# A change to a kernel

A Trainium2 kernel in raw Bass. Each change is traced through the code before it is run; then its result is given, and at the end why.

## The inputs

From the reference program:

~~~python
D_MODEL = 2048
BATCH = 1
SEQ = 256
DEPTH = 1
DEC_BATCH = 8
DEC_SEQ = 8
PAST_LEN = 256
PAGE_SIZE = 128
N_HEADS = 16
HEAD_DIM = D_MODEL // N_HEADS
KV_HEADS = 4
Q_PER_KV = N_HEADS // KV_HEADS
IDX_HEADS = 16
IDX_DIM = 64
TOPK_MAX = 256
Q_BLOCK = 64
N_BUCKETS = 32
MAX_DISTANCE = 128
HG_EXPAND = 128
HG_HEADS = D_MODEL // HG_EXPAND
HG_DK = HG_EXPAND
HG_DV = D_MODEL // HG_HEADS
HG_CHUNK = 32
MEM_LEN = 256
X_HEADS = 4
X_HEAD_DIM = D_MODEL // X_HEADS
D_FF = 11 * D_MODEL // 4
CONV_W = 3
EPS = 1e-6
A_WIDTH = N_HEADS * HEAD_DIM
KV_WIDTH = KV_HEADS * HEAD_DIM
B_WIDTH = HG_HEADS * HG_DV
HG_KWIDTH = HG_HEADS * HG_DK
MERGE_WIDTH = A_WIDTH
MIX_SIZES = (A_WIDTH, KV_WIDTH, KV_WIDTH, IDX_HEADS * IDX_DIM, IDX_HEADS, IDX_DIM,
             HG_KWIDTH, HG_KWIDTH, B_WIDTH, B_WIDTH, MERGE_WIDTH, MERGE_WIDTH)
MIX_WIDTH = sum(MIX_SIZES)
kernel_name = 'hybrid_dsa_hgrn2_memxattn_convffn_step'
~~~

The reference program's inputs, by name, type and shape:

~~~text
x_prompt: float32 [1, 256, 2048]
x_sample: float32 [8, 8, 2048]
mem_prompt: float32 [1, 256, 2048]
cache_k: float32 [1, 20, 128, 4, 128]
cache_v: float32 [1, 20, 128, 4, 128]
cache_idx_k: float32 [1, 20, 128, 64]
cache_mem_k: float32 [1, 8, 256, 4, 512]
cache_mem_v: float32 [1, 8, 256, 4, 512]
state_hgrn: float32 [1, 8, 16, 128, 128]
state_conv: float32 [1, 8, 2, 5632]
page_table: int32 [8, 2]
rel_bias: float32 [32, 16]
hg_lb: float32 [2, 2048]
g_pre_mix: float32 [1, 2048]
w_in: float32 [1, 2048, 16464]
hg_norm: float32 [1, 2048]
w_out: float32 [1, 2048, 2048]
g_post_mix: float32 [1, 2048]
g_pre_x: float32 [1, 2048]
g_mem: float32 [1, 2048]
w_xq: float32 [1, 2048, 2048]
w_xk: float32 [1, 2048, 2048]
w_xv: float32 [1, 2048, 2048]
w_xo: float32 [1, 2048, 2048]
g_post_x: float32 [1, 2048]
g_pre_ffn: float32 [1, 2048]
w_up: float32 [1, 2048, 11264]
conv_w: float32 [1, 3, 5632]
conv_b: float32 [1, 5632]
w_down: float32 [1, 5632, 2048]
g_post_ffn: float32 [1, 2048]
~~~

## The kernel

This version passes the check below. Parts that the changes do not touch are left out, as marked.

~~~python
import math
from contextlib import ExitStack
import numpy as np
import concourse.bass as bass
from concourse import mybir
FP32 = mybir.dt.float32
FP32R = mybir.dt.float32r
I32 = mybir.dt.int32
ALU = mybir.AluOpType
ACT = mybir.ActivationFunctionType
AX = mybir.AxisListType
P = 128
D = 2048
KD = D // P
# ... lines 15 to 17 left out
T = SEQ + NS
# ... lines 19 to 33 left out
LVS = 3
# ... lines 35 to 37 left out
EPS = 1e-6
# ... lines 39 to 100 left out
class Steps:
    def __init__(self, eng, sem):
        self.eng, self.sem, self.base, self.n = eng, sem, 0, 0
    def did(self, ins):
        ins.then_inc(self.sem, 1)
        self.n += 1
    def sync(self):
        self.eng.wait_ge(self.sem, self.base + self.n)
    def then(self, ins):
        self.did(ins)
        self.sync()
# ... lines 112 to 117 left out
def hybrid_layer(nc, A, O, const_dram):
    ctx = ExitStack()
    with ctx:
        def sem(name):
            return ctx.enter_context(nc.semaphore(name))
# ... lines 123 to 126 left out
        hT = ctx.enter_context(nc.sbuf_tensor("h", [P, KD, T], FP32))[:]
# ... lines 128 to 130 left out
        psum = ctx.enter_context(nc.psum_tensor("psum", [P, 8 * 512], FP32))
# ... lines 132 to 152 left out
        def bank(i, n=1):
            return psum[:, 512 * i:512 * (i + n)]
# ... lines 155 to 158 left out
        ident, ones = const("ident"), const("ones")
# ... lines 160 to 167 left out
        small = take(64)
        sqacc = take(T)
        rstd = take(T)
        var = take(T)
        ntmp = take(T)
        SQ_AT = top[0]
        sqbuf = take(2, T)
# ... lines 175 to 177 left out
        G_PRE_MIX, G_HG, G_POST_MIX, G_PRE_X, G_MEM, G_POST_X, G_PRE_FFN, G_POST_FFN = \
# ... lines 179 to 281 left out
        kx = take(2, 2, D)
        assert top[0] <= SPLIT_AT
        kx_slot = [kx[:, 0], kx[:, 1],
                   hT.rearrange("p a b -> p (a b)")[:, 0:2 * D].rearrange("p (m d) -> p m d", m=2)]
# ... lines 286 to 301 left out
        top[0] = BASE + 3 * D
# ... lines 303 to 311 left out
        y_hi = [alias("y_high0", arena_at + 4 * X_AT, DOWN_K, T)] + [alias(f"y_high{j}", arena_at + 4 * (top[0] + (j - 1) * part), DOWN_K, T) for j in range(1, R)]
        y_lo = [alias(f"y_low{j}", arena_at + 4 * (BASE + j * part), DOWN_K, T) for j in range(R)]
# ... lines 314 to 323 left out
        y_rows = take(3, D)
        S = {n: sem(n) for n in """
            xT_saved xT_back rows_loaded0 rows_loaded1 rows_loaded2 rows_loaded3 ident_loaded xh_saved const_loaded
            par_loaded pages_loaded wik_loaded ikpage_loaded rel_loaded slab_used bank_free act_step dve_step small_in
            small_out sumsq_done setup_mm setup_evac x_T x_evac rows_act h_ready m_T m_evac ik_mm ik_evac idx_zero
            iw_evac idx_mm idx_free page_T page_evac dup_ready iqs_ready sidx_mm sidx_relu sidx_sum selected out_T
            out_evac out_sent memo_sent bias_stored bias_loaded bm_ready s_mm s_read s_max s_exp s_prob p_T p_evac
            pv_mm o_rows o_evac k_loaded0 k_loaded1 v_loaded0 v_loaded1 kt_T kt_evac b_staged f_gate gate_log gate_sum
            gate_ready f_ready logf_ready d_ready e_ready qk_ready a_mm aT_ready ke_T keN_ready s1_mm s1_ready st_mm
            vm_ready o_mm osq_ready ss_mm v_ready r_seed st_ready state_sent head_done pcol_ready sold_loaded0
            sold_loaded1 sq_added n_sum n_mm n_var n_seed n_t n_x n_sq slab_hi slab_lo in_hi in_lo h_low half_low v_T
            v_evac side_high side_low y_high y_low kx_loaded0 kx_loaded1 kx_loaded2 kx_T kx_edve kx_eact qm_zero
            qm_ready sx_mm sx_max sx_exp sx_prob sx_pevac px_max px_exp px_prob px_T px_evac vx_mm vx_evac ox_evac
            ox_T x_parked x_fetched conv_loaded conv_T conv_evac ctx_ready c_ready g_ready y_done cn_T cn_evac xo_T
            xo_edve xo_eact final_sent
            """.split()}
        N = type("Semaphores", (), S)
        slab_ready = [sem(f"slab{j}_ready") for j in range(R)]
        k_loaded, v_loaded = [N.k_loaded0, N.k_loaded1], [N.v_loaded0, N.v_loaded1]
        sold_loaded = [N.sold_loaded0, N.sold_loaded1]
        rows_loaded = [N.rows_loaded0, N.rows_loaded1, N.rows_loaded2, N.rows_loaded3]
        kx_loaded = [N.kx_loaded0, N.kx_loaded1, N.kx_loaded2]
# ... lines 346 to 358 left out
        B_OUT = B_HG + 6 * NHG
        B_XQ, B_XO = B_OUT + KD, B_OUT + 2 * KD
        B_UP = B_XO + KD
        B_DOWN = B_UP + 2 * FT
        B_END = B_DOWN + R * KD
        IN_FIRST, IN_OUT = 0, 4
        IN_XQ = IN_OUT + 4
        IN_XO = IN_XQ + KD
        IN_UP = IN_XO + 4
        FREE = 0
# ... lines 369 to 371 left out
        X_S = float(512) ** -0.5
# ... lines 373 to 395 left out
        def _(sp):
# ... lines 397 to 400 left out
            def slab(s, j, src):
# ... lines 402 to 475 left out
            sp.dma_start(xT, xt_dram).then_inc(N.x_fetched, 16)
            sp.wait_ge(N.cn_evac, 11)
            sp.dma_start(O["new_conv_prompt"][0, 0], x_out[0:2, :]).then_inc(N.final_sent, 16)
            sp.dma_start(O["new_conv_sample"][0].rearrange("b j f -> (b j) f"), x_out[2:18, :])\
              .then_inc(N.final_sent, 16)
            for q in range(4):
                c = slice(q * 512, (q + 1) * 512)
                sp.wait_ge(N.xo_eact, 3 * q + 3 - (q == 3))
                if q == 3:
                    sp.wait_ge(N.xo_edve, 1)
                sp.dma_start(O["y_prompt"][0].rearrange("(m p) d -> p m d", p=P)[:, :, c], y_rows[:, 0:2, c])\
                  .then_inc(N.final_sent, 16)
                sp.dma_start(O["y_sample"].rearrange("b t d -> (b t) d")[:, c], y_rows[0:NS, 2, c]).then_inc(N.final_sent, 16)
            sp.wait_ge(N.final_sent, 160)
        @block.tensor
        def _(pe):
            mm, tr = nc.tensor.matmul, nc.tensor.transpose
            def three_products(j, n, lo, split, count, b=None, chunks=False):
                out = bank(j % 2 if b is None else b)[:, 0:T]
                pe.wait_ge(N.slab_hi, n)
# ... lines 496 to 502 left out
                pe.wait_ge(N.slab_lo, n)
# ... lines 504 to 506 left out
            def by_chunks(s0, tiles, lo, hi_ready, lo_ready, between=None):
                n0 = s0 - B_SPLIT
                def high_part(j, q):
                    if j == 0:
                        hi_ready(q)
                    if q == 0:
                        pe.wait_ge(N.slab_hi, n0 + j + 1)
                        pe.wait_ge(N.slab_lo, n0 + j + 1)
# ... lines 515 to 517 left out
                def low_part(j, q):
                    if j == 0:
                        lo_ready(q)
                    for k in range(4 * q, 4 * q + 4):
                        last = mm(bank(j)[:, 0:T], w_hi[:, j, k, :], lo[:, k, :], start=False, stop=k == KD - 1)
                    if q == 3:
                        last.then_inc(N.slab_used, 1)
                pe.wait_ge(N.bank_free, s0 + FREE)
                for q in range(4):
                    high_part(0, q)
                    if q and tiles > 1:
                        high_part(1, q - 1)
                    if q:
                        low_part(0, q - 1)
                    if q > 1 and tiles > 1:
                        low_part(1, q - 2)
                    if between is not None and q > 1:
# ... lines 535 to 545 stand in the diff
            def next_tiles(s0, lo, split, count):
                for j in range(2, R):
                    three_products(j, s0 - B_SPLIT + j + 1, lo, split, count, b=4 + j).then_inc(N.slab_used, 1)
            def project_split(s0, tiles, lo, split, count):
                by_chunks(s0, 2, lo, chunk_waits(N.in_hi, IN_OUT if s0 == B_OUT else IN_XO), chunk_waits(split, count - 4))
                next_tiles(s0, lo, split, count)
                with pe.Fori(1, tiles // R) as it:
                    for j in range(R):
                        pe.wait_ge(N.bank_free, it * R + s0 + j + FREE - 1)
# ... lines 555 to 574 left out
            pe.wait_ge(N.small_in, 3)
            for m, (t0, rows) in enumerate(TOK):
                last = mm(bank(1)[:, t0:t0 + rows], ones[0:rows], diag[0:rows, m, 0:rows], start=True, stop=True)
            last.then_inc(N.setup_mm, 1)
            rows_T(2)
            for n in range(2):
                pe.wait_ge(slab_ready[n], 16)
                for k in range(KD):
                    if n == 0:
                        pe.wait_ge(N.h_ready, k + 1)
                    last = mm(bank(n)[:, 0:T], ring[:, n, k, :], hT[:, k, :], start=k == 0, stop=k == KD - 1)
                last.then_inc(N.slab_used, 1)
            def tile(n):
                pe.wait_ge(N.bank_free, n - 1)
                pe.wait_ge(N.in_hi, IN_FIRST + 4)
                three_products(n % R, n - B_SPLIT + 1, h_lo, N.in_lo, IN_FIRST + 4, chunks=n == 2).then_inc(N.slab_used, 1)
# ... lines 591 to 600 left out
            def index_keys():
                pe.wait_ge(N.side_low, 1)
# ... lines 603 to 815 left out
            def head(it, e, last_head=False):
# ... lines 817 to 841 left out
                pe.wait_ge(N.bank_free, it * 12 + B_HG + 6 * e + 3 + FREE)
                for m, (t0, rows) in enumerate(TOK):
                    last = tr(bank(7)[0:rows, m * P:(m + 1) * P], vf[:, t0:t0 + rows], ident)
                last.then_inc(N.v_T, 1)
# ... lines 846 to 857 left out
                pe.wait_ge(N.v_evac, KVH + k1)
# ... lines 859 to 893 left out
                mm(bank(7)[:, 0:T], ones, osq, start=True, stop=True).then_inc(N.ss_mm, 1)
            by_chunks(B_HG, 1, h_lo, lambda q: pe.wait_ge(rows_loaded[q], 32), lambda q: None)
            with pe.Fori(0, NHG // 2 - 1) as it:
                head(it, 0)
# ... lines 898 to 905 stand in the diff
                    mm(bank(j)[:, 0:T], w_hi[:, j, f, :], x_hi[:, f, :], start=f == 0, stop=False)
                def low_weights(j, f, stop=False):
# ... lines 908 to 912 left out
                pe.wait_ge(N.bank_free, s0 + FREE)
                pe.wait_ge(N.slab_hi, n0 + 2)
                pe.wait_ge(N.slab_lo, n0 + 1)
                for q in range(4):
                    for f in range(4 * q, 4 * q + 4):
                        pe.wait_ge(N.in_hi, in_hi + f + 1)
                        high(0, f)
                        low_weights(0, f)
                    if q:
                        pe.wait_ge(N.h_low, KD * i + 4 * q)
                        low_rows(0, q - 1)
                    else:
                        pe.wait_ge(N.half_low, i + 1)
# ... lines 926 to 931 left out
                pe.wait_ge(N.h_low, KD * (i + 1))
                low_rows(0, 3, stop=True).then_inc(N.slab_used, 1)
                low_rows(1, 3)
                pe.wait_ge(N.slab_lo, n0 + 2)
# ... lines 936 to 938 left out
                three_products(2, n0 + 3, h_lo, N.h_low, KD * (i + 1), b=6).then_inc(N.slab_used, 1)
                pe.wait_ge(N.n_sum, i + 1)
                mm(bank(3)[:, 0:T], ones, zq[:, 0], start=True, stop=True).then_inc(N.n_mm, 1)
                three_products(3, n0 + 4, h_lo, N.h_low, KD * (i + 1), b=7).then_inc(N.slab_used, 1)
                with pe.Fori(1, tiles // R) as it:
                    for j in range(R):
# ... lines 945 to 952 stand in the diff
                i, dt = c // XD, c % XD
                slot, loaded = kx_item(i)
                if dt == 0:
                    pe.wait_ge(kx_loaded[slot], loaded)
                if c >= 3:
                    pe.wait_ge(N.kx_edve, chunk_before(c))
                    pe.wait_ge(N.kx_eact, chunk_before(c))
# ... lines 960 to 964 left out
                last.then_inc(N.kx_T, 1)
            def chunk_scores(c):
                b, dt = c // XD, c % XD
                pe.wait_ge(N.kx_edve, c + 1)
                pe.wait_ge(N.kx_eact, c + 1)
# ... lines 970 to 981 left out
                last.then_inc(N.sx_mm, 1)
            chunk_T(0)
            chunk_T(1)
            pe.wait_ge(N.qm_ready, DB)
            for c in range(K_CHUNKS):
# ... lines 987 to 989 left out
                if c == XD * DB + 1:
                    pe.wait_ge(N.sx_prob, 2)
# ... lines 992 to 994 left out
                    last.then_inc(N.px_T, 1)
            def sample_values(b):
# ... lines 997 to 1004 left out
                last.then_inc(N.vx_mm, 1)
            def prompt_values(x):
                if x >= 2:
                    pe.wait_ge(N.px_evac, x - 1)
# ... lines 1009 to 1012 left out
                last.then_inc(N.px_T, 1)
                pe.wait_ge(N.px_evac, x + 1)
                for dt in range(XD):
                    n = x * XD + dt
                    if n >= 2:
                        pe.wait_ge(N.vx_evac, n - 1)
# ... lines 1019 to 1021 left out
                    last.then_inc(N.vx_mm, 1)
            def values_T(g):
                pe.wait_ge(N.ox_evac, g + 1)
                for dt in range(XD):
                    last = tr(bank(2 + g)[:, dt * P:(dt + 1) * P], oS[:, g, dt * P:(dt + 1) * P], ident)
                last.then_inc(N.ox_T, 1)
            pe.wait_ge(N.sx_pevac, DB)
            sample_values(0)
            sample_values(1)
            pe.wait_ge(N.px_prob, 2)
# ... lines 1032 to 1035 left out
            values_T(0)
            sample_values(6)
            sample_values(7)
# ... lines 1039 to 1046 stand in the diff
                          ident[0:16, 0:16])
            last.then_inc(N.conv_T, 1)
            first_tiles(B_UP, 1, IN_UP, 2 * FT)
            pe.wait_ge(N.y_done, FT)
            with pe.Fori(0, KD // 2) as it:
                for e in range(2):
                    pe.wait_ge(N.bank_free, it * 2 + B_DOWN + e + FREE - 1)
                    for j in range(R):
                        pe.wait_ge(N.slab_lo, it * 8 + B_DOWN - B_SPLIT + 4 * e + j + 1)
                        for k in range(DOWN_K):
                            if k == 0:
                                pe.wait_ge(N.y_low, Y_PARTS[j])
                            if j == 1 and k == Y_CUT:
                                pe.wait_ge(N.y_low, Y_PARTS[j] + 1)
                            wh = wd_hi[:, j % 2, k, :]
                            mm(bank(e)[:, 0:T], wh, y_hi[j][:, k, :], start=j == 0 and k == 0, stop=False)
                            mm(bank(e)[:, 0:T], wh, y_lo[j][:, k, :], start=False, stop=False)
                            last = mm(bank(e)[:, 0:T], w_lo[:, j, k, :], y_hi[j][:, k, :], start=False,
# ... lines 1065 to 1071 stand in the diff
                    pe.wait_ge(N.cn_evac, g - 1)
                last = tr(bank(4 + g % 2)[0:18, c * P:(c + 1) * P], conv_new[:, f, :], ident)
                if c == 3:
                    last.then_inc(N.cn_T, 1)
            for i in range(12):
                q, m = i // 3, i % 3
                t0, rows = TOK[m]
                pe.wait_ge(N.n_x, 8 + q + 1)
                if i >= 4:
                    pe.wait_ge(N.xo_eact, i - 3)
                for c in range(4):
                    last = tr(bank(OUT_BANKS[i % 4])[0:rows, c * P:(c + 1) * P], xT[:, 4 * q + c, t0:t0 + rows], ident)
                last.then_inc(N.xo_T, 1)
        @block.vector
        def _(dve):
            V = nc.vector
            st = Steps(dve, N.dve_step)
            def refine(r, v, tmp):
                st.then(V.tensor_tensor(tmp, r, r, ALU.mult))
# ... lines 1091 to 1102 stand in the diff
                V.tensor_copy(xT[:, 4 * q:4 * q + 4, m * P:(m + 1) * P], bank(2 + i % 6).rearrange("p (c t) -> p c t", c=4))\
                    .then_inc(N.x_evac, 1)
            for i in range(6):
                rows_evac(i)
            dve.wait_ge(N.sumsq_done, 3)
            V.tensor_scalar(small[:, 8:11], small[:, 0:3], 1.0 / D, EPS, ALU.mult, ALU.add).then_inc(N.small_in, 1)
# ... lines 1109 to 1111 left out
            dve.wait_ge(N.small_in, 2)
            st.then(refine(small[:, 24:27], small[:, 8:11], small[:, 32:35]))
            dve.wait_ge(N.ident_loaded, 16)
            for m in range(3):
                last = V.tensor_scalar(diag[:, m], ident, small[:, 24 + m:25 + m], None, ALU.mult)
            last.then_inc(N.small_in, 1)
# ... lines 1118 to 1122 left out
            st.then(V.tensor_copy(rstd, bank(1)[:, 0:T]))
            dve.wait_ge(N.setup_evac, 1)
            dve.wait_ge(N.x_evac, 8)
            for f in range(KD):
                dve.wait_ge(N.rows_act, f // 4 + 1)
                V.scalar_tensor_tensor(hT[:, f], xT[:, f], G_PRE_MIX[:, f:f + 1], rstd, ALU.mult, ALU.mult)\
# ... lines 1129 to 1133 left out
            for q in range(4):
                c = slice(4 * q, 4 * q + 4)
                dve.wait_ge(N.in_hi, IN_FIRST + q + 1)
                V.tensor_tensor(h_lo[:, c], hT[:, c], x_hi[:, c].bitcast(FP32), ALU.subtract).then_inc(N.in_lo, 1)
            low(4)
            l0, l1 = par[:, 1, 0:16], par[:, 1, 16:32]
            t0_, t1_, t2_, t3_ = [sqbuf[:, 0, 16 * i:16 * i + 16] for i in range(4)]
            st.then(V.tensor_tensor(t0_, l0, l1, ALU.max))
            st.then(V.tensor_tensor(t1_, l0, t0_, ALU.subtract))
            V.tensor_tensor(t2_, l1, t0_, ALU.subtract).then_inc(N.small_in, 1)
# ... lines 1144 to 1153 left out
            st.did(V.tensor_scalar(head_par[:, :, 1], head_par[:, :, 0], -1.0, 1.0, ALU.mult, ALU.add))
            st.did(V.tensor_copy(head_par[:, :, 2], G_HG))
# ... lines 1156 to 1160 left out
            V.tensor_scalar(small[:, 11:13], small[:, 3:5], 1.0 / D, EPS, ALU.mult, ALU.add).then_inc(N.small_in, 1)
            dve.wait_ge(N.side_high, 1)
# ... lines 1163 to 1341 left out
            def head(it, e, last_head=False):
# ... lines 1343 to 1350 left out
                for l in range(LV):
                    w, half = (T if l < LVS else SEQ), 2 ** l
# ... lines 1353 to 1394 left out
                st.did(V.scalar_tensor_tensor(s2, s1, eb[:, SEQ - 1:SEQ], bank(5)[:, 0:P], ALU.mult, ALU.add))
# ... lines 1396 to 1404 left out
                V.tensor_scalar(osq, bank(7)[:, 0:T], 1.0 / P, EPS, ALU.mult, ALU.add).then_inc(N.v_ready, 1)
# ... lines 1406 to 1409 left out
                st.then(refine(o_r, osq, ntmp))
# ... lines 1411 to 1428 left out
            head(NHG // 2 - 1, 0)
            head(NHG // 2 - 1, 1, last_head=True)
# ... lines 1431 to 1443 stand in the diff
                if half == 0:
                    dve.wait_ge(N.slab_hi, n - B_SPLIT + 1)
                V.tensor_tensor(w_lo[:, j, c], ring[:, j, c], w_hi[:, j % 2, c].bitcast(FP32), ALU.subtract)\
# ... lines 1447 to 1462 stand in the diff
                    V.tensor_tensor(chunk(xT, q), chunk(xT, q), chunk(hT, q), ALU.add).then_inc(N.n_x, 1)
                def low_rows(q):
                    dve.wait_ge(N.n_x, 4 * i + q + 1)
                    for f in range(4 * q, 4 * q + 4):
                        dve.wait_ge(N.in_hi, in_hi + f + 1)
                        V.scalar_tensor_tensor(h_lo[:, f], xT[:, f], g_pre[:, f:f + 1], x_hi[:, f].bitcast(FP32),
                                               ALU.mult, ALU.subtract).then_inc(N.h_low, 1)
                add(0)
                add(1)
                low_rows(0)
                add(2)
                low_rows(1)
                add(3)
# ... lines 1476 to 1492 stand in the diff
                    dve.wait_ge(N.sx_mm, c - 2)
                V.tensor_copy(kxT[:, c % 3, 0:2].rearrange("p a b -> p (a b)"), bank(chunk_bank(c))).then_inc(N.kx_edve, 1)
            def sample_max(g):
                dve.wait_ge(N.sx_mm, 16 * (g + 1))
                st.then(V.tensor_reduce(smx2[:, 8, g:g + 1], bank(g)[:, 0:MEM], AX.X, ALU.max, negate=True))
                V.tensor_scalar(smx2[:, 8, 2 + g:3 + g], smx2[:, 8, g:g + 1], X_S, None, ALU.mult).then_inc(N.sx_max, 1)
            def sample_normalise(g):
                dve.wait_ge(N.sx_exp, g + 1)
                st.then(V.reciprocal(smx2[:, 9, 2 + g:3 + g], smx2[:, 9, g:g + 1]))
                V.tensor_scalar(px[:, g], px[:, g], smx2[:, 9, 2 + g:3 + g], None, ALU.mult).then_inc(N.sx_prob, 1)
            for n in range(KD):
                dve.wait_ge(N.slab_used, B_XQ + n + 1)
                V.tensor_tensor(qx[:, n], bank(n % 2 if n not in (2, 3) else 4 + n)[:, 0:T], rstd, ALU.mult)\
                    .then_inc(N.bank_free, 1)
                if 2 <= n < KD - 2:
                    slab_low(B_XQ + n + 2, (n + 2) % R)
# ... lines 1509 to 1514 left out
            dve.wait_ge(N.px_T, 1)
            dve.wait_ge(N.qm_zero, 2)
            for b in range(DB):
                g, e = b // 4, b % 4
                V.tensor_copy(pxm[:, g, e].rearrange("p (n c) -> p n c", c=32)[:, :, DT * e:DT * (e + 1)],
                              bank(0)[:, g * 2 * P:(g + 1) * 2 * P].rearrange("p (n c) -> p n c", c=32)
                              [:, :, DT * e:DT * (e + 1)]).then_inc(N.sx_pevac, 1)
            dve.wait_ge(N.sx_mm, K_CHUNKS)
            for qt in range(2):
                s3 = bank(4 + 2 * qt, 2).rearrange("p (x m) -> p x m", x=XH)
                st.then(V.tensor_reduce(smx2[:, qt, :], s3, AX.X, ALU.max, negate=True))
                V.tensor_scalar(smx2[:, 2 + qt, :], smx2[:, qt, :], X_S, None, ALU.mult).then_inc(N.px_max, 1)
            for qt in range(2):
                dve.wait_ge(N.px_exp, 4 * qt + 4)
                st.then(V.reciprocal(smx2[:, qt, :], smx2[:, 4 + qt, :]))
                V.tensor_tensor(pp[:, qt], pp[:, qt], smx2[:, qt, :].rearrange("p (x o) -> p x o", o=1)
                                .broadcast_to([P, XH, MEM]), ALU.mult).then_inc(N.px_prob, 1)
            for j in range(2):
# ... lines 1533 to 1539 stand in the diff
                .then_inc(N.conv_evac, 1)
            st.did(V.memset(a_ext[:, :, 0:2], 0.0))
            st.sync()
            def conv_gate(it, e, more, ba=0, bz=1):
                f1 = it * 2 + e + 1
                s1 = it * R + B_UP + 2 * e + 1
                def scaled_a():
                    dve.wait_ge(N.slab_used, s1)
                    st.did(V.tensor_tensor(a_ext[:, e, 2:SEQ + 2], bank(ba)[:, 0:SEQ], rstd[:, 0:SEQ], ALU.mult))
                    V.tensor_tensor(a_ext[:, e, SEQ + 2:].rearrange("p (b t) -> p b t", t=DT + 2)[:, :, 2:DT + 2],
                                    bank(ba)[:, SEQ:T].rearrange("p (b t) -> p b t", t=DT),
                                    rstd[:, SEQ:T].rearrange("p (b t) -> p b t", t=DT), ALU.mult).then_inc(N.bank_free, 1)
                scaled_a()
                if more:
                    slab_low(it * R + B_UP + 2 * e + 2, (2 * e + 2) % R)
                dve.wait_ge(N.ctx_ready, it * 4 + 2 * e + 2)
                dve.wait_ge(N.bank_free, it * 4 + B_UP + 2 * e + 1 + FREE)
# ... lines 1557 to 1561 left out
                st.did(V.tensor_scalar(cp, ap[:, 0:SEQ], pcf[:, e, 0:1], pcf[:, e, 3:4], ALU.mult, ALU.add))
                st.then(V.tensor_scalar(cs, asm[:, :, 0:DT], pcf[:, e, 0:1], pcf[:, e, 3:4], ALU.mult, ALU.add))
                st.did(V.scalar_tensor_tensor(cp, ap[:, 1:SEQ + 1], pcf[:, e, 1:2], cp, ALU.mult, ALU.add))
                st.then(V.scalar_tensor_tensor(cs, asm[:, :, 1:DT + 1], pcf[:, e, 1:2], cs, ALU.mult, ALU.add))
                st.did(V.scalar_tensor_tensor(cp, ap[:, 2:SEQ + 2], pcf[:, e, 2:3], cp, ALU.mult, ALU.add))
                V.scalar_tensor_tensor(cs, asm[:, :, 2:DT + 2], pcf[:, e, 2:3], cs, ALU.mult, ALU.add)\
                    .then_inc(N.c_ready, 1)
                dve.wait_ge(N.slab_used, s1 + 1)
                V.tensor_tensor(zb[:, e], bank(bz)[:, 0:T], rstd, ALU.mult).then_inc(N.bank_free, 1)
                if more:
                    slab_low(it * R + B_UP + 2 * e + 3, (2 * e + 3) % R)
                tail = conv_new[:, ds(it * 2 + e, 1), :].rearrange("p o c -> p (o c)")
                st.did(V.tensor_copy(tail[:, 0:2], ap[:, SEQ:SEQ + 2]))
                st.did(V.tensor_copy(tail[:, 2:18].rearrange("p (b t) -> p b t", t=2), asm[:, :, DT:DT + 2]))
                dve.wait_ge(N.g_ready, f1)
                dve.wait_ge(N.bank_free, s1 + 1 + FREE)
                V.tensor_tensor(yT[:, ds(it * 2 + e, 1)].rearrange("p o t -> p (o t)"), gl[:, e], zb[:, e], ALU.mult)\
                    .then_inc(N.y_done, 1)
# ... lines 1580 to 1587 left out
            def y_low(j, c):
                dve.wait_ge(N.y_high, Y_PARTS[j] + (c.start > 0))
                V.tensor_tensor(y_lo[j][:, c], yT[:, j * DOWN_K + c.start:j * DOWN_K + c.stop], y_hi[j][:, c].bitcast(FP32),
                                ALU.subtract).then_inc(N.y_low, 1)
            def down_low(it, e, j):
                dve.wait_ge(N.slab_hi, it * 8 + B_DOWN - B_SPLIT + 4 * e + j + 1)
                V.tensor_tensor(w_lo[:, j, 0:DOWN_K], ring[:, j, 0:DOWN_K], wd_hi[:, j % 2].bitcast(FP32), ALU.subtract)\
                    .then_inc(N.slab_lo, 1)
            gates(1, 5)
            y_low(0, slice(0, DOWN_K))
# ... lines 1598 to 1602 left out
            y_low(1, slice(0, Y_CUT))
            y_low(1, slice(Y_CUT, DOWN_K))
            st.then(V.memset(sqacc, 0.0))
            y_low(2, slice(0, DOWN_K))
            down_low(0, 0, 2)
            y_low(3, slice(0, DOWN_K))
            def down_tile(it, e, last, first=False):
                for j in range(3 if first else 1, R):
                    down_low(it, e, j)
                if not last:
# ... lines 1613 to 1619 stand in the diff
            down_tile(0, 0, False, first=True)
            down_tile(0, 1, False)
            with dve.Fori(1, KD // 2 - 1) as it:
                st.enter(it - 1, 2)
                down_tile(it, 0, False)
                down_tile(it, 1, False)
            st.leave(KD // 2 - 2)
# ... lines 1627 to 1633 stand in the diff
                st.then(V.tensor_tensor(chunk(hT, q), chunk(hT, q), bcast(rstd, 4), ALU.mult))
                V.tensor_tensor(chunk(xT, q), chunk(xT, q), chunk(hT, q), ALU.add).then_inc(N.n_x, 1)
            dve.wait_ge(N.xo_T, 11)
            V.tensor_copy(y_rows[:, 1, 3 * 512:D], bank(OUT_BANKS[10 % 4])).then_inc(N.xo_edve, 1)
        @block.scalar
        def _(act):
# ... lines 1640 to 1647 left out
            act.wait_ge(N.small_in, 1)
            for m, (_, rows) in enumerate(TOK):
                act.wait_ge(rows_loaded[m], 16)
                F(junk[0:rows], x_rows[0:rows, m], ACT.Square, accum_out=small[0:rows, m:m + 1]).then_inc(N.sumsq_done, 1)
                act.wait_ge(N.sumsq_done, m + 1)
            act.wait_ge(N.small_in, 2)
            st.then(F(small[:, 16:19], small[:, 8:11], ACT.Ln))
            F(small[:, 24:27], small[:, 16:19], ACT.Exp, scale=-0.5).then_inc(N.small_out, 1)
# ... lines 1656 to 1659 left out
            def slab_high(j, ready):
                act.wait_ge(slab_ready[j], ready)
                F(w_hi[:, j % 2], ring[:, j], ACT.Copy).then_inc(N.slab_hi, 1)
# ... lines 1663 to 1665 left out
            def input_chunk(q):
                c = slice(4 * q, 4 * q + 4)
                act.wait_ge(N.h_ready, 4 * q + 4)
                F(x_hi[:, c], hT[:, c], ACT.Copy).then_inc(N.in_hi, 1)
# ... lines 1670 to 1675 left out
            def evacuate(n, dst):
                act.wait_ge(N.slab_used, n + 1)
                F(dst, bank(n % 2)[:, 0:T], ACT.Copy).then_inc(N.bank_free, 1)
# ... lines 1679 to 1689 left out
            act.wait_ge(N.small_in, 4)
            F(sqbuf[:, 0, 16:48], sqbuf[:, 0, 16:48], ACT.Exp).then_inc(N.small_out, 1)
# ... lines 1692 to 1869 left out
            def evacuate_split(s0, i, gain):
                for f in range(KD):
                    n = s0 + f + 2
                    b = f % 2 if f not in (2, 3) else 4 + f
# ... lines 1874 to 1883 stand in the diff
                for q in chunks:
                    if heads:
                        act.wait_ge(N.head_done, heads * (q + 1))
                    F(x_hi[:, 4 * q:4 * q + 4], src[:, 4 * q:4 * q + 4], ACT.Copy).then_inc(N.in_hi, 1)
            act.wait_ge(N.o_evac, H + DB)
            act.wait_ge(N.memo_sent, 128)
            def forget(it, e):
                s0 = it * 12 + B_HG + 6 * e
                act.wait_ge(N.slab_used, s0 + 1)
                F(f_e, bank((6 * e) % 2)[:, 0:T], ACT.Exp, scale=-1.0).then_inc(N.bank_free, 1)
                act.wait_ge(N.bank_free, s0 + FREE + 1)
                st.then(F(f_e, f_e, ACT.Ln, bias=ones[:, 0:1]))
                F(f_k, f_e, ACT.Exp, scale=-1.0).then_inc(N.f_gate, 1)
            def head(it, e, last_head=False):
# ... lines 1898 to 1906 left out
                F(hq, b(1)[:, 0:T], ACT.Copy).then_inc(N.bank_free, 1)
                high(1)
                act.wait_ge(N.f_ready, k1)
                F(eb, f_e, ACT.Ln).then_inc(N.logf_ready, 1)
                act.wait_ge(N.slab_used, s0 + 3)
                act.wait_ge(N.head_done, it * 2 + e)
                F(vf, b(2)[:, 0:T], ACT.Copy).then_inc(N.bank_free, 1)
                high(2)
                act.wait_ge(N.d_ready, k1)
                st.did(F(lev[:, 0:LVS], lev[:, 0:LVS], ACT.Exp))
                st.did(F(lev[:, LVS:LV, 0:SEQ], lev[:, LVS:LV, 0:SEQ], ACT.Exp))
                st.did(F(ke, ke, ACT.Exp))
                F(eb, f_b, ACT.Exp).then_inc(N.e_ready, 1)
                act.wait_ge(N.slab_used, s0 + 4)
                st.did(F(hgr, b(3)[:, 0:T], ACT.Copy))
                F(gate[:, 2], b(3)[:, 0:T], ACT.Exp, scale=-1.0).then_inc(N.bank_free, 1)
                act.wait_ge(N.v_T, KVH + k1)
                st.did(F(vh[:, 0:2], bank(7)[:, 0:2 * P].rearrange("p (m c) -> p m c", m=2), ACT.Copy))
                F(vh[0:NS, 2], bank(7)[0:NS, 2 * P:3 * P], ACT.Copy).then_inc(N.v_evac, 1)
                high(3)
                act.wait_ge(N.slab_used, s0 + 5)
                F(gate[:, 0], b(4)[:, 0:T], ACT.Exp, scale=-1.0).then_inc(N.bank_free, 1)
                high(4)
                act.wait_ge(N.ke_T, k1)
                st.did(F(keN[:, 0:2], bank(7)[:, 0:2 * P].rearrange("p (m c) -> p m c", m=2), ACT.Copy))
                F(keN[0:NS, 2], bank(7)[0:NS, 2 * P:3 * P], ACT.Copy).then_inc(N.keN_ready, 1)
                act.wait_ge(N.slab_used, s0 + 6)
                F(gate[:, 1], b(5)[:, 0:T], ACT.Exp, scale=-1.0).then_inc(N.bank_free, 1)
                act.wait_ge(N.bank_free, s0 + FREE + 6)
                F(gate, gate, ACT.Ln, bias=ones[:, 0:1]).then_inc(N.gate_log, 1)
# ... lines 1937 to 1942 left out
                F(gate[:, 0:2], gate[:, 0:2], ACT.Exp, scale=-1.0).then_inc(N.gate_ready, 1)
# ... lines 1944 to 1947 left out
                F(osq, bank(6)[:, 0:T], ACT.Square).then_inc(N.osq_ready, 1)
# ... lines 1949 to 1951 left out
                st.then(F(o_r, osq, ACT.Ln))
                F(o_r, o_r, ACT.Exp, scale=-0.5).then_inc(N.r_seed, 1)
# ... lines 1954 to 1956 left out
                st.enter(it, 2 * 8)
                head(it, 0)
                head(it, 1)
# ... lines 1960 to 1971 stand in the diff
                    act.wait_ge(N.n_x, 4 * i + q + 1)
                    for f in range(4 * q, 4 * q + 4):
                        F(x_hi[:, f], xT[:, f], ACT.Copy, scale=g_pre[:, f:f + 1]).then_inc(N.in_hi, 1)
                    if q:
                        squares(q - 1)
                squares(3)
                act.wait_ge(N.slab_used, s0 + 1)
                slab_high((s0 + 2) % R, 16 * ((s0 + 2) // R + 1))
                act.wait_ge(N.slab_used, s0 + 2)
                slab_high((s0 + 3) % R, 16 * ((s0 + 3) // R + 1))
                seed(nv + 1)
            input_high(zq, 4, range(3, 4))
            act.wait_ge(N.state_sent, 32 * NHG)
            evacuate_split(B_OUT, 0, G_POST_MIX)
            between(0, 1, G_PRE_X, B_XQ)
            for n in range(B_XQ + 4, B_XQ + KD):
                act.wait_ge(N.slab_used, n - 1)
                slab_high(n % R, 16 * (n // R + 1))
            act.wait_ge(N.qm_zero, 1)
            act.wait_ge(N.bank_free, B_XQ + KD + FREE)
            for b in range(DB):
                g, e = b // 4, b % 4
                F(qm[:, g, :, 32 * e + DT * e:32 * e + DT * (e + 1)], qx[:, :, SEQ + b * DT:SEQ + (b + 1) * DT], ACT.Copy)\
                    .then_inc(N.qm_ready, 1)
            def sample_exp(g):
                act.wait_ge(N.sx_max, g + 1)
                F(px[:, g], bank(g)[:, 0:MEM], ACT.Exp, bias=smx2[:, 8, 2 + g:3 + g], scale=X_S,
                  accum_out=smx2[:, 9, g:g + 1]).then_inc(N.sx_exp, 1)
            for c in range(K_CHUNKS):
                act.wait_ge(N.kx_T, c + 1)
                if c >= 3:
                    act.wait_ge(N.sx_mm, c - 2)
                F(kxT[:, c % 3, 2:4].rearrange("p a b -> p (a b)"), bank(chunk_bank(c) + 1), ACT.Copy).then_inc(N.kx_eact, 1)
# ... lines 2005 to 2008 left out
            for qt in range(2):
                act.wait_ge(N.px_max, qt + 1)
                for x in range(XH):
                    F(pp[:, qt, x], bank(4 + 2 * qt + x // 2)[:, (x % 2) * MEM:(x % 2 + 1) * MEM], ACT.Exp,
                      bias=smx2[:, 2 + qt, x:x + 1], scale=X_S, accum_out=smx2[:, 4 + qt, x:x + 1]).then_inc(N.px_exp, 1)
            def prompt_out(x):
                act.wait_ge(N.px_T, x + 2)
                F(ppT[:, x % 2], bank(2 + x % 2), ACT.Copy).then_inc(N.px_evac, 1)
                for dt in range(XD):
                    n = x * XD + dt
                    act.wait_ge(N.vx_mm, P_AT[x] + dt)
                    F(qx[:, n, 0:SEQ], bank(4 + n % 2)[:, 0:SEQ], ACT.Copy).then_inc(N.vx_evac, 1)
            def sample_rows_out(g):
                act.wait_ge(N.vx_mm, V_AT[4 * g + 3])
                F(oS[:, g], bank(1 - g), ACT.Copy).then_inc(N.ox_evac, 1)
            def values_out(g):
                act.wait_ge(N.ox_T, g + 1)
                F(qx[:, :, SEQ + 32 * g:SEQ + 32 * (g + 1)].rearrange("p (x d) c -> p x d c", x=XH),
                  bank(2 + g).rearrange("p (d x c) -> p x d c", d=XD, x=XH), ACT.Copy).then_inc(N.vx_evac, 1)
# ... lines 2028 to 2035 left out
            act.wait_ge(N.vx_evac, KD + 2)
            input_high(qx)
            evacuate_split(B_XO, 1, G_POST_X)
            between(1, 3, G_PRE_FFN, B_UP)
            def conv_input(it, e, more):
                s0 = it * 4 + B_UP + 2 * e
                ready = it * 16 + 16 * ((B_UP + 2 * e + 2) // R + 1)
# ... lines 2043 to 2048 left out
                act.wait_ge(N.y_done, two_back(it, 2, e))
                act.wait_ge(N.c_ready, it * 2 + e + 1)
                F(gl[:, e], cv[:, e], ACT.Gelu_apprx_tanh).then_inc(N.g_ready, 1)
# ... lines 2052 to 2057 left out
            def y_high(j, c):
                F(y_hi[j][:, c], yT[:, j * DOWN_K + c.start:j * DOWN_K + c.stop], ACT.Copy).then_inc(N.y_high, 1)
            def down_high(it, e, j, first=False):
# ... lines 2061 to 2063 left out
                F(wd_hi[:, j % 2], ring[:, j, 0:DOWN_K], ACT.Copy).then_inc(N.slab_hi, 1)
            inputs(1, 6)
            act.wait_ge(N.x_parked, 16)
            act.wait_ge(N.y_done, 12)
            y_high(0, slice(0, DOWN_K))
# ... lines 2069 to 2073 left out
            act.wait_ge(N.y_done, FT)
            act.wait_ge(N.slab_used, B_DOWN)
            y_high(1, slice(0, Y_CUT))
            y_high(1, slice(Y_CUT, DOWN_K))
            y_high(2, slice(0, DOWN_K))
            down_high(0, 0, 2)
# ... lines 2080 to 2086 stand in the diff
                    down_high(it, e, j)
                if not last:
                    down_high(it, e + 1, 0)
# ... lines 2090 to 2094 left out
                F(hT[:, ds(it * 2 + e, 1)].rearrange("p o t -> p (o t)"), bank(e)[:, 0:T], ACT.Copy).then_inc(N.bank_free, 1)
            down_tile(0, 0, False, first=True)
            down_tile(0, 1, False)
            with act.Fori(1, KD // 2 - 1) as it:
                down_tile(it, 0, False)
                down_tile(it, 1, False)
# ... lines 2101 to 2107 stand in the diff
            for i in range(12):
                q, m = i // 3, i % 3
                rows = TOK[m][1]
                if i != 10:
                    act.wait_ge(N.xo_T, i + 1)
                    F(y_rows[0:rows, m, q * 512:(q + 1) * 512], bank(OUT_BANKS[i % 4])[0:rows], ACT.Copy).then_inc(N.xo_eact, 1)
        @block.gpsimd
        def _(pool):
# ... lines 2116 to 2134 left out
            pool.wait_ge(N.v_evac, KVH)
# ... lines 2136 to 2188 left out
            def head(it, e, last_head=False):
# ... lines 2190 to 2193 left out
                pool.wait_ge(N.v_evac, KVH + k1)
# ... lines 2195 to 2210 left out
            pool.wait_ge(N.head_done, NHG)
            pool.wait_ge(N.state_sent, 32 * NHG)
            G.memset(qm, 0.0).then_inc(N.qm_zero, 1)
# ... lines 2214 to 2220 stand in the diff
                for e in range(2):
                    f = ds(it * 2 + e, 1)
                    pool.wait_ge(N.y_done, two_back(it, 2, e))
                    G.tensor_copy(pcf[:, e], conv_par[:, f, :].rearrange("p o c -> p (o c)")).then_inc(N.ctx_ready, 1)
                    G.tensor_copy(a_ext[:, e, SEQ + 2:].rearrange("p (b t) -> p b t", t=DT + 2)[:, :, 0:2],
                                  conv_old[:, f, :].rearrange("p o (b t) -> p (o b) t", t=2)).then_inc(N.ctx_ready, 1)
# ... lines 2227 to 2229 left out
OUT_SHAPES = {
    "y_prompt": (1, SEQ, D), "y_sample": (DB, DT, D),
# ... lines 2232 to 2250 left out
~~~

## The check

Each version is built for the chip and then run in the instruction-level simulator with its race detector on. The run must end, and the outputs must be finite and agree with the reference within bounds. A version can fail by a data race, a semaphore race, a deadlock, NaN or inf, wrong values, a read of memory that it has not written, or a refusal by the build. The simulator fills memory that was never written with NaN and refuses most reads of bytes that still belong to an earlier tile.

## Change 1, to the kernel above

~~~diff
--- before.py
+++ after.py
@@ -535,11 +535,10 @@
                         between(q - 2)
                 if between is not None:
                     between(2)
+                low_part(0, 3)
                 if tiles > 1:
                     high_part(1, 3)
                     low_part(1, 2)
-                low_part(0, 3)
-                if tiles > 1:
                     low_part(1, 3)
             def chunk_waits(ready, at, per=1):
                 return lambda q: pe.wait_ge(ready, at + per * (q + 1))
@@ -898,8 +897,13 @@
                 head(it, 1)
             head(NHG // 2 - 1, 0)
             head(NHG // 2 - 1, 1, last_head=True)
-            def norm_sums():
-                mm(bank(2)[:, 0:T], ones, sqacc, start=True, stop=True).then_inc(N.n_mm, 1)
+            def norm_sums(i):
+                pe.wait_ge(N.sq_added, (KD - 1) * (i + 1))
+                for b in (2, 3):
+                    mm(bank(b)[:, 0:T], ones, sqacc, start=True, stop=False)
+                pe.wait_ge(N.n_sq, 5 * i + 1)
+                for b in (2, 3):
+                    mm(bank(b)[:, 0:T], ones, sqbuf[:, 1], start=False, stop=True).then_inc(N.n_mm, 1)
             def first_tiles(s0, i, in_hi, tiles):
                 n0 = s0 - B_SPLIT
                 def high(j, f):
@@ -945,8 +949,7 @@
                         pe.wait_ge(N.bank_free, it * R + s0 + j + FREE - 1)
                         three_products(j, it * R + n0 + j + 1, h_lo, N.h_low, KD * (i + 1)).then_inc(N.slab_used, 1)
             project_split(B_OUT, 16, zq_lo, N.in_lo, 8)
-            pe.wait_ge(N.sq_added, KD)
-            norm_sums()
+            norm_sums(0)
             first_tiles(B_XQ, 0, IN_XQ, 16)
             pe.wait_ge(N.bank_free, B_XQ + KD + FREE)
             def chunk_T(c):
@@ -1039,8 +1042,7 @@
             values_T(1)
             pe.wait_ge(N.vx_evac, KD + 2)
             project_split(B_XO, 16, zq_lo, N.in_lo, 12)
-            pe.wait_ge(N.sq_added, 2 * KD)
-            norm_sums()
+            norm_sums(1)
             pe.wait_ge(N.conv_loaded, 16)
             for f in range(FT):
                 last = tr(bank(4 + f // 32)[:, (f % 32) * 16:(f % 32) * 16 + 16], conv_rows[0:16, f * P:(f + 1) * P],
@@ -1065,7 +1067,8 @@
                                       stop=j == R - 1 and k == DOWN_K - 1)
                         last.then_inc(N.slab_used, 1)
             pe.wait_ge(N.n_sum, 3)
-            norm_sums()
+            for b in (2, 3):
+                mm(bank(b)[:, 0:T], ones, sqacc, start=True, stop=True).then_inc(N.n_mm, 1)
             for f in range(FT):
                 g, c = f // 4, f % 4
                 if c == 0 and g >= 2:
@@ -1091,12 +1094,17 @@
                 st.then(V.tensor_tensor(tmp, tmp, v, ALU.mult))
                 st.then(V.tensor_scalar(tmp, tmp, -0.5, 1.5, ALU.mult, ALU.add))
                 return V.tensor_tensor(r, r, tmp, ALU.mult)
+            def refine_half(r, half, tmp):
+                st.then(V.tensor_tensor(tmp, r, r, ALU.mult))
+                st.then(V.tensor_tensor(tmp, tmp, half, ALU.mult))
+                return V.scalar_tensor_tensor(r, tmp, 1.5, r, ALU.add, ALU.mult)
             def slab_low(n, j):
                 dve.wait_ge(N.slab_hi, n - B_SPLIT + 1)
                 V.tensor_tensor(w_lo[:, j], ring[:, j], w_hi[:, j % 2].bitcast(FP32), ALU.subtract).then_inc(N.slab_lo, 1)
             def low(n):
                 slab_low(n, n % R)
-            V.memset(small, 1.0).then_inc(N.small_in, 1)
+            V.memset(small[:, 63:64], EPS)
+            V.memset(small[:, 0:63], 1.0).then_inc(N.small_in, 1)
             def rows_evac(i):
                 m, q = i // 4, i % 4
                 dve.wait_ge(N.x_T, i + 1)
@@ -1431,13 +1439,13 @@
             dve.wait_ge(N.head_done, NHG)
             def squares_split(s0, i):
                 st.then(V.memset(sqacc, 0.0))
-                for f in range(KD):
+                for f in range(KD - 1):
                     if f < 2:
                         slab_low(s0 + f + 2, f + 2)
                     dve.wait_ge(N.bank_free, s0 + FREE + f + 1)
                     V.tensor_tensor(sqacc, sqacc, sqbuf[:, f % 2], ALU.add).then_inc(N.sq_added, 1)
-                    dve.wait_ge(N.sq_added, i * KD + f + 1)
-                    if 2 <= f < KD - 1:
+                    dve.wait_ge(N.sq_added, i * (KD - 1) + f + 1)
+                    if 2 <= f:
                         slab_low(s0 + f + 2, (f + 2) % R)
             def slab_low_part(n, j, half):
                 c = slice(8 * half, 8 * half + 8)
@@ -1447,16 +1455,17 @@
                     .then_inc(N.slab_lo if half else N.half_low, 1)
             def chunk(a, q):
                 return a[:, 4 * q:4 * q + 4]
-            def inverse_root(b, nv, n_mm, slab=None):
+            def inverse_root(nv, n_mm, slab=None):
                 dve.wait_ge(N.n_mm, n_mm)
-                V.tensor_scalar(var, bank(b)[:, 0:T], 1.0 / D, EPS, ALU.mult, ALU.add).then_inc(N.n_var, 1)
+                V.tensor_scalar(var, bank(3)[:, 0:T], -0.5 / D, -0.5 * EPS, ALU.mult, ALU.add).then_inc(N.n_var, 1)
                 if slab is not None:
                     slab_low_part(slab, slab % R, 0)
                 dve.wait_ge(N.n_seed, nv)
                 dve.wait_ge(N.n_var, nv)
-                st.then(refine(rstd, var, ntmp))
-            def between(i, nv, g_pre, mmv, in_hi, s0):
-                inverse_root(2, nv, mmv, s0 + 1)
+                st.then(refine_half(rstd, var, ntmp))
+            def between(i, nv, g_pre, in_hi, s0):
+                inverse_root(nv, 3 * i + 2, s0 + 1)
+                dve.wait_ge(N.bank_free, s0 + FREE)
                 dve.wait_ge(N.xT_back, 16)
                 def add(q):
                     st.then(V.tensor_tensor(chunk(hT, q), chunk(hT, q), bcast(rstd, 4), ALU.mult))
@@ -1476,17 +1485,17 @@
                 low_rows(2)
                 low_rows(3)
                 slab_low_part(s0 + 1, 1, 1)
-                dve.wait_ge(N.n_sq, 4 * (i + 1))
+                dve.wait_ge(N.n_sq, 5 * (i + 1))
                 st.then(V.tensor_tensor(zq[:, 0:8], zq[:, 0:8], zq[:, 8:16], ALU.add))
                 slab_low(s0 + 2, 2)
                 st.then(V.tensor_tensor(zq[:, 0:4], zq[:, 0:4], zq[:, 4:8], ALU.add))
                 st.then(V.tensor_tensor(zq[:, 0:2], zq[:, 0:2], zq[:, 2:4], ALU.add))
                 V.tensor_tensor(zq[:, 0], zq[:, 0], zq[:, 1], ALU.add).then_inc(N.n_sum, 1)
                 slab_low(s0 + 3, 3)
-                inverse_root(3, nv + 1, mmv + 1)
+                inverse_root(nv + 1, 3 * i + 3)
             input_low(zq, zq_lo, IN_OUT, range(1, 4))
             squares_split(B_OUT, 0)
-            between(0, 1, G_PRE_X, 1, IN_XQ, B_XQ)
+            between(0, 1, G_PRE_X, IN_XQ, B_XQ)
             def chunk_evac(c):
                 dve.wait_ge(N.kx_T, c + 1)
                 if c >= 3:
@@ -1533,7 +1542,7 @@
                 slab_low(B_XO + j, j)
             input_low(qx, zq_lo, IN_XO)
             squares_split(B_XO, 1)
-            between(1, 3, G_PRE_FFN, 3, IN_UP, B_UP)
+            between(1, 3, G_PRE_FFN, IN_UP, B_UP)
             dve.wait_ge(N.conv_T, 1)
             st.did(V.tensor_copy(conv_old.rearrange("p f c -> p (f c)")[:, 0:512], bank(4)))
             V.tensor_copy(conv_old.rearrange("p f c -> p (f c)")[:, 512:FT * 16], bank(5)[:, 0:FT * 16 - 512])\
@@ -1613,7 +1622,7 @@
                     down_low(it, e + 1, 0)
                 y = hT[:, ds(it * 2 + e, 1)].rearrange("p o t -> p (o t)")
                 dve.wait_ge(N.bank_free, it * 2 + B_DOWN + FREE + e + 1)
-                n = it * 2 + 2 * KD + e + 1
+                n = it * 2 + 2 * (KD - 1) + e + 1
                 V.tensor_tensor(ntmp, y, y, ALU.mult).then_inc(N.sq_added, 1)
                 dve.wait_ge(N.sq_added, n)
                 st.then(V.tensor_tensor(sqacc, sqacc, ntmp, ALU.add))
@@ -1627,7 +1636,7 @@
             down_tile(KD // 2 - 1, 0, False)
             down_tile(KD // 2 - 1, 1, True)
             V.memset(rstd[:, 0:1], 0.0).then_inc(N.n_sum, 1)
-            inverse_root(2, 5, 5)
+            inverse_root(5, 8)
             dve.wait_ge(N.x_fetched, 16)
             for q in range(4):
                 dve.wait_ge(N.n_t, 4 * q + 4)
@@ -1874,10 +1883,14 @@
                     act.wait_ge(N.slab_used, s0 + f + 1)
                     if f < 2:
                         slab_high(n % R, 16 * (n // R + 1))
-                    F(hT[:, f], bank(b)[:, 0:T], ACT.Copy, scale=gain[:, f:f + 1])
                     if f >= 2:
-                        act.wait_ge(N.sq_added, i * KD + f - 1)
-                    F(sqbuf[:, f % 2], bank(b)[:, 0:T], ACT.Square).then_inc(N.bank_free, 1)
+                        act.wait_ge(N.sq_added, i * (KD - 1) + f - 1)
+                    if f < KD - 1:
+                        F(hT[:, f], bank(b)[:, 0:T], ACT.Copy, scale=gain[:, f:f + 1])
+                        F(sqbuf[:, f % 2], bank(b)[:, 0:T], ACT.Square).then_inc(N.bank_free, 1)
+                    else:
+                        F(sqbuf[:, f % 2], bank(b)[:, 0:T], ACT.Square).then_inc(N.n_sq, 1)
+                        F(hT[:, f], bank(b)[:, 0:T], ACT.Copy, scale=gain[:, f:f + 1]).then_inc(N.bank_free, 1)
                     if f >= 2:
                         slab_high(n % R, 16 * (n // R + 1))
             def input_high(src, heads=0, chunks=range(4)):
@@ -1960,12 +1973,18 @@
             st.leave(NHG // 2 - 1)
             head(NHG // 2 - 1, 0)
             head(NHG // 2 - 1, 1, last_head=True)
+            def root_seed():
+                F(rstd, rstd, ACT.Exp, scale=-0.5).then_inc(N.n_seed, 1)
             def seed(nv):
                 act.wait_ge(N.n_var, nv)
-                st.then(F(rstd, var, ACT.Ln))
-                F(rstd, rstd, ACT.Exp, scale=-0.5).then_inc(N.n_seed, 1)
+                st.then(F(rstd, var, ACT.Ln, scale=-2.0))
+                root_seed()
+            def seed_of_sums(n_mm):
+                act.wait_ge(N.n_mm, n_mm)
+                st.then(F(rstd, bank(2)[:, 0:T], ACT.Ln, scale=1.0 / D, bias=small[:, 63:64]))
+                root_seed()
             def between(i, nv, g_pre, s0):
-                seed(nv)
+                seed_of_sums(3 * i + 1)
                 def squares(q):
                     F(zq[:, 4 * q:4 * q + 4], xT[:, 4 * q:4 * q + 4], ACT.Square).then_inc(N.n_sq, 1)
                 for q in range(4):
@@ -2080,7 +2099,7 @@
             y_high(3, slice(0, DOWN_K))
             down_high(0, 0, 3)
             def scaled(f):
-                act.wait_ge(N.sq_added, 2 * KD + f + 1)
+                act.wait_ge(N.sq_added, 2 * (KD - 1) + f + 1)
                 F(hT[:, f], hT[:, f], ACT.Copy, scale=G_POST_FFN[:, f:f + 1]).then_inc(N.n_t, 1)
             def down_tile(it, e, last, first=False):
                 for j in range(R if first else 1, R):
@@ -2101,7 +2120,7 @@
             down_tile(KD // 2 - 1, 0, False)
             down_tile(KD // 2 - 1, 1, True)
             scaled(KD - 1)
-            seed(5)
+            seed_of_sums(7)
             for g in range(FT // 4):
                 act.wait_ge(N.cn_T, g + 1)
                 F(x_out[0:18, g * 512:(g + 1) * 512], bank(4 + g % 2)[0:18], ACT.Copy).then_inc(N.cn_evac, 1)
@@ -2214,7 +2233,7 @@
             pool.wait_ge(N.slab_used, B_XQ + KD)
             G.memset(pxm, 0.0).then_inc(N.qm_zero, 1)
             pool.wait_ge(N.h_low, 2 * KD)
-            pool.wait_ge(N.n_sq, 8)
+            pool.wait_ge(N.n_sq, 10)
             pool.dma_start(xt_dram, xT).then_inc(N.x_parked, 16)
             pool.wait_ge(N.conv_evac, 1)
             with pool.Fori(0, FT // 2) as it:
~~~

### Trace

1. Hunks in order.
   - `by_chunks`: `low_part(0, 3)` moves ahead of `high_part(1, 3)` and `low_part(1, 2)`; banks 0 and 1, `slab_used`.
   - `norm_sums(i)`: sums into banks 2 and 3 from `sqacc` and `sqbuf[:, 1]`; waits `sq_added`, `n_sq`; two `n_mm` increments. Both call sites change.
   - Final sums: banks 2 and 3, two `n_mm` increments.
   - `refine_half` is new; `small[:, 63:64]` now holds EPS.
   - `squares_split`: 15 adds instead of 16.
   - `inverse_root`: reads bank 3 and writes minus half the variance; `between` gains a `bank_free` wait; `n_sq` becomes 5 per round.
   - Vector down tile: `sq_added` offset 2*(KD-1); last call `inverse_root(5, 8)`.
   - `evacuate_split`: wait moved, last tile reordered with `n_sq`.
   - `seed`, `seed_of_sums`, `scaled`, and the pool wait `n_sq` 10.

2. `by_chunks`. After the loop, `high_part(0, 0..3)`, `low_part(0, 0..2)`, `high_part(1, 0..2)` and `low_part(1, 0..1)` are issued. Now `low_part(0, 3)` closes bank 0, then bank 1 gets high 3, low 2, low 3. Bank 1 keeps its order, and `slab_used` still rises for tile 0 before tile 1. With `tiles` 1 nothing changes. Could the earlier release harm tile 1? The Scalar engine then reads bank 0 and rewrites `w_hi[:, 0]` for tile 2, while `low_part(1, ..)` reads `w_hi[:, 1]`. The `lo_ready(3)` wait is met by Vector work that needs only `x_hi`, so no cycle arises. Closed.

3. `sq_added`. Round i adds f = 0..14, 15 increments. The tensor queue waits 15(i+1): 15 and 30. The Scalar engine waits `i * (KD - 1) + f - 1` for f >= 2: f = 2 waits 1 (add 0 done, slot 0 free); f = 8 waits 7 (add 6 done); f = 15 waits 14, so add 13, the last reader of `sqbuf[:, 1]`, is done. The down phase starts at 30: tile 0 waits 31, and `scaled(0)` waits 31. Consistent.

4. Can the moved wait deadlock? Scalar step f needs add f-2, which needs `bank_free` of step f-2 and the `slab_low` after add f-3, whose `slab_hi` comes at the end of Scalar step f-3. For f < 2 `slab_high` precedes the evacuation, as `slab_low` precedes the add. The slab set is unchanged: the old guard `2 <= f < KD - 1` and the new range both give 2..14. No cycle.

5. Last tile. Step 15 does Square into `sqbuf[:, 1]` with `n_sq`, then Copy into `hT[:, 15]` with `bank_free`. Tensor waits `n_sq` 1, then 6. Round 0 gives 1 + 4 = 5, round 1 ends at 10; Vector waits 5 and 10, pool 10. Only the Scalar engine increments it in the printed lines. Vector no longer waits on tile 15 in `squares_split`; does `add(3)` read `hT[:, 15]` too early? `dve.wait_ge(N.bank_free, s0 + FREE)` with s0 = B_XQ = B_OUT + 16 is the count after step 15. Closed.

6. `n_mm`. Round 0: sums give 1 (bank 2) and 2 (bank 3), then `first_tiles` gives 3. Round 1: 4, 5, 6. Final: 7, 8. Scalar waits 1, 4, 7; Vector waits 2, 3, 5, 6, 8. All agree with the bank each one reads.

7. PSUM banks. Each bank has its own accumulation group with `start=True` first, so the Trainium skill's PSUM page on `first_mm` clearing a bank raises no clash: banks 2 and 3 are separate zero regions. Scalar may read bank 2 while bank 3 is written or read by Vector; different banks do not collide. Is bank 3 free when now written earlier? The projection uses banks 0, 1, 6, 7. In round 0, `sq_added` 15 implies Vector is past the heads and, through `bank_free`, so is Scalar. In round 1, `vx_evac` KD + 2 came before `project_split`, covering `values_out` on banks 2 and 3. The later bank 3 matmul waits `n_sum`, after the Vector read of bank 3 had finished by `n_var`. Bank 2's later writes follow `in_hi` waits that come after Scalar's Ln. At the end, output transposes wait `n_x`, behind `n_seed`. Closed.

8. `rstd`. Scalar now writes it at `seed_of_sums` without `n_var`. Do earlier Vector readers remain? `n_mm` 1 follows `sq_added` 15, issued after the heads; `n_mm` 4 follows 30, after the `qx` products. Those reads precede on Vector's strict FIFO, as the Trainium skill's PSUM page describes that queue. At the end `V.memset(rstd[:, 0:1], 0.0)` increments `n_sum`, which the matmul awaits before `n_mm` 7. Closed.

9. Arithmetic. `var` = -(v/2), with v = sum/D + EPS. `refine_half` gives (r*r*(-v/2) + 1.5)*r, the same Newton step. `seed` takes Ln(-2 var) = Ln(v), positive. `seed_of_sums` takes Ln(sum/D + bias). The operand forms are ones the code already uses: a scalar pointer bias, and `scalar_tensor_tensor` with one SBUF stream in place.

10. `small[:, 63:64]`. Written first in Vector's program, before `small_in` rises on the next memset; Scalar reads it many waits later. Printed uses of `small` reach column 34; uses in left-out lines cannot be checked. No printed line overwrites column 63.

11. `sqbuf[:, 1]` read by two matmuls. Its next writers: Vector is behind `n_mm` 3i+2; Scalar's next round is behind later `slab_used` values, issued after those matmuls. `SQ_AT` hints at an overlay defined in lines left out. In `between` Scalar writes `rstd`, `x_hi`, `zq`, `w_hi`; its writes to `x_hi` and `zq` wait `n_x`, behind Vector's wait for the second sum. `sqacc` is cleared only after Vector's `n_mm` wait. `n_var` and `n_seed` run 1..5 as waited.

12. Weighing. Every new count meets its constant, and no printed access is unordered. The riskiest new access is the tensor read of `sqbuf[:, 1]`, closed by `pe.wait_ge(N.n_sq, 5 * i + 1)` before and `n_mm` after. What remains is unseen aliasing of `sqbuf` or column 63. The forecast is a pass.

Verdict before the run: it passes the check (chance of passing: 86 in 100).

### Result

The version passed the check. It also gave the right result on a Trainium2 chip.

## Why change 1 passed

A near version failed with a data race:

~~~text
PsumBankConflict: PSUM bank conflict (core 0): Activation READ(psum) and the earlier DVE READ(psum) both use PSUM bank 2, partitions 0-31, and nothing orders them: the earlier instruction is DVE instruction #1385 and engine Activation is only synchronized with DVE instructions through #1383.
[cut]
~~~

From that version to this one (the hunks that bear on the fault; one other is left out):

~~~diff
--- before.py
+++ after.py
@@ -900,7 +900,9 @@
             def norm_sums(i):
                 pe.wait_ge(N.sq_added, (KD - 1) * (i + 1))
-                mm(bank(2)[:, 0:T], ones, sqacc, start=True, stop=False)
+                for b in (2, 3):
+                    mm(bank(b)[:, 0:T], ones, sqacc, start=True, stop=False)
                 pe.wait_ge(N.n_sq, 5 * i + 1)
-                mm(bank(2)[:, 0:T], ones, sqbuf[:, 1], start=False, stop=True).then_inc(N.n_mm, 1)
+                for b in (2, 3):
+                    mm(bank(b)[:, 0:T], ones, sqbuf[:, 1], start=False, stop=True).then_inc(N.n_mm, 1)
             def first_tiles(s0, i, in_hi, tiles):
                 n0 = s0 - B_SPLIT
@@ -1066,5 +1068,6 @@
                         last.then_inc(N.slab_used, 1)
             pe.wait_ge(N.n_sum, 3)
-            mm(bank(2)[:, 0:T], ones, sqacc, start=True, stop=True).then_inc(N.n_mm, 1)
+            for b in (2, 3):
+                mm(bank(b)[:, 0:T], ones, sqacc, start=True, stop=True).then_inc(N.n_mm, 1)
             for f in range(FT):
                 g, c = f // 4, f % 4
@@ -1453,14 +1456,14 @@
             def chunk(a, q):
                 return a[:, 4 * q:4 * q + 4]
-            def inverse_root(b, nv, slab=None):
-                dve.wait_ge(N.n_mm, nv)
-                st.did(V.tensor_scalar(var, bank(b)[:, 0:T], -0.5 / D, -0.5 * EPS, ALU.mult, ALU.add))
+            def inverse_root(nv, n_mm, slab=None):
+                dve.wait_ge(N.n_mm, n_mm)
+                V.tensor_scalar(var, bank(3)[:, 0:T], -0.5 / D, -0.5 * EPS, ALU.mult, ALU.add).then_inc(N.n_var, 1)
                 if slab is not None:
                     slab_low_part(slab, slab % R, 0)
                 dve.wait_ge(N.n_seed, nv)
-                st.sync()
+                dve.wait_ge(N.n_var, nv)
                 st.then(refine_half(rstd, var, ntmp))
             def between(i, nv, g_pre, in_hi, s0):
-                inverse_root(2, nv, s0 + 1)
+                inverse_root(nv, 3 * i + 2, s0 + 1)
                 dve.wait_ge(N.bank_free, s0 + FREE)
                 dve.wait_ge(N.xT_back, 16)
@@ -1490,5 +1493,5 @@
                 V.tensor_tensor(zq[:, 0], zq[:, 0], zq[:, 1], ALU.add).then_inc(N.n_sum, 1)
                 slab_low(s0 + 3, 3)
-                inverse_root(3, nv + 1)
+                inverse_root(nv + 1, 3 * i + 3)
             input_low(zq, zq_lo, IN_OUT, range(1, 4))
             squares_split(B_OUT, 0)
@@ -1634,5 +1637,5 @@
             down_tile(KD // 2 - 1, 1, True)
             V.memset(rstd[:, 0:1], 0.0).then_inc(N.n_sum, 1)
-            inverse_root(2, 5)
+            inverse_root(5, 8)
             dve.wait_ge(N.x_fetched, 16)
             for q in range(4):
@@ -1971,10 +1974,16 @@
             head(NHG // 2 - 1, 0)
             head(NHG // 2 - 1, 1, last_head=True)
-            def seed(b, nv):
-                act.wait_ge(N.n_mm, nv)
-                st.then(F(rstd, bank(b)[:, 0:T], ACT.Ln, scale=1.0 / D, bias=small[:, 63:64]))
+            def root_seed():
                 F(rstd, rstd, ACT.Exp, scale=-0.5).then_inc(N.n_seed, 1)
+            def seed(nv):
+                act.wait_ge(N.n_var, nv)
+                st.then(F(rstd, var, ACT.Ln, scale=-2.0))
+                root_seed()
+            def seed_of_sums(n_mm):
+                act.wait_ge(N.n_mm, n_mm)
+                st.then(F(rstd, bank(2)[:, 0:T], ACT.Ln, scale=1.0 / D, bias=small[:, 63:64]))
+                root_seed()
             def between(i, nv, g_pre, s0):
-                seed(2, nv)
+                seed_of_sums(3 * i + 1)
                 def squares(q):
                     F(zq[:, 4 * q:4 * q + 4], xT[:, 4 * q:4 * q + 4], ACT.Square).then_inc(N.n_sq, 1)
@@ -1990,5 +1999,5 @@
                 act.wait_ge(N.slab_used, s0 + 2)
                 slab_high((s0 + 3) % R, 16 * ((s0 + 3) // R + 1))
-                seed(3, nv + 1)
+                seed(nv + 1)
             input_high(zq, 4, range(3, 4))
             act.wait_ge(N.state_sent, 32 * NHG)
@@ -2112,5 +2121,5 @@
             down_tile(KD // 2 - 1, 1, True)
             scaled(KD - 1)
-            seed(2, 5)
+            seed_of_sums(7)
             for g in range(FT // 4):
                 act.wait_ge(N.cn_T, g + 1)
~~~

The likeliest break was the point where Scalar and Vector both read the sums. Both engines now start from `n_mm` without waiting for each other, so a shared bank would be a conflict: the PSUM page counts two reads by different engines in one bank and quadrant as a collision.

In the near version `norm_sums` wrote bank 2 alone with one increment. `inverse_root(2, nv, ...)` and `seed(2, nv)` both waited for the same `n_mm` count and then read `bank(b)`. The message names that bank, partitions 0-31, an Activation read and an earlier DVE read, synchronised only through #1383 against #1385. The pair is likely Scalar's `Ln` and Vector's `tensor_scalar` into `var`; which of the bank 2 sites it was is not shown.

`for b in (2, 3):` closes it. Scalar reads `bank(2)` after `n_mm` 1, 4 and 7; Vector reads `bank(3)` after 2, 5 and 8. The middle sum exists only in bank 3, so there Vector alone reads PSUM, after 3 and 6, and `seed(nv + 1)` waits for `n_var` and reads `var` in SBUF. By the printed lines, the near version's `seed(3, nv + 1)` had the same shape on bank 3; no message names it.

The trace in hindsight. Step 7 decided it: "Scalar may read bank 2 while bank 3 is written or read by Vector; different banks do not collide." Step 6 supplies the counts, which hold on recount: sums 1 and 2, then 3; 4 and 5, then 6; 7 and 8.



Steps 2, 8, 10 and 11 rest partly on left-out lines: `input_low`, whether the heads use `rstd`, other uses of `small`, and what overlays `sqbuf`. For `rstd` before the second round a printed line also serves: Scalar's `act.wait_ge(N.bank_free, B_XQ + KD + FREE)` follows the `qx` products. The pass settles the doubts over column 63 and `sqbuf` for the simulated run, and the chip run gave right results as well.

To carry over. When a change lets Scalar and Vector each start from the same matmul result, check that they read different PSUM banks or are ordered, because two reads of one bank and quadrant already collide; then match every count of the shared semaphore to the bank its waiter reads.
